# A change to a kernel

A Trainium2 kernel in raw Bass. Each change is traced through the code before it is run; then its result is given, and at the end why.

## The inputs

From the reference program:

~~~python
D_MODEL = 1024
BATCH = 1
SEQ = 256
DEPTH = 2
DEC_BATCH = 8
DEC_SEQ = 4
PAST_LEN = 2048
PAGE_SIZE = 128
N_MIXERS = 2
N_A_LAYERS = (DEPTH + 1) // 2
N_B_LAYERS = DEPTH // 2
D_RNN = D_MODEL
N_RG_BLOCKS = 16
RG_BLOCK = D_RNN // N_RG_BLOCKS
RG_CONV_W = 4
RG_C = 8.0
D_CONV = D_MODEL
CONF_CONV_W = 31
N_KEYS = 128
N_EXPERTS = N_KEYS * N_KEYS
N_RHEADS = 8
D_KEY = 256
D_HALF = D_KEY // 2
TOPK = 16
EXPERT_BLOCK = 128
EPS = 1e-6
kernel_name = 'hawk_conformer_peer_hybrid_step'
~~~

The reference program's inputs, by name, type and shape:

~~~text
x_prompt: float32 [1, 256, 1024]
x_sample: float32 [8, 4, 1024]
state_rglru_h: float32 [1, 8, 1024]
state_rglru_conv: float32 [1, 8, 3, 1024]
state_conformer_conv: float32 [1, 8, 30, 1024]
norm_mix: float32 [2, 1024]
norm_ffn: float32 [2, 1024]
norm_final: float32 [1024]
rg_w_in: float32 [1, 1024, 2048]
rg_conv_w: float32 [1, 4, 1024]
rg_conv_b: float32 [1, 1024]
rg_w_a: float32 [1, 16, 64, 64]
rg_b_a: float32 [1, 1024]
rg_w_i: float32 [1, 16, 64, 64]
rg_b_i: float32 [1, 1024]
rg_lambda: float32 [1, 1024]
rg_w_out: float32 [1, 1024, 1024]
cf_w_pw1: float32 [1, 1024, 2048]
cf_b_pw1: float32 [1, 2048]
cf_dw_w: float32 [1, 31, 1024]
cf_dw_b: float32 [1, 1024]
cf_ln_g: float32 [1, 1024]
cf_ln_b: float32 [1, 1024]
cf_w_pw2: float32 [1, 1024, 1024]
cf_b_pw2: float32 [1, 1024]
peer_w_q: float32 [2, 1024, 2048]
peer_sub_keys: float32 [2, 8, 2, 128, 128]
peer_u: float32 [2, 16384, 1024]
peer_v: float32 [2, 16384, 1024]
~~~

## The kernel

This version passes the check below. Parts that the changes do not touch are left out, as marked.

~~~python
from contextlib import ExitStack
import concourse.bass as bass
from concourse import mybir
ALU = mybir.AluOpType
ACT = mybir.ActivationFunctionType
AX_X = mybir.AxisListType.X
F32 = mybir.dt.float32
F32R = mybir.dt.float32r
BF16 = mybir.dt.bfloat16
U32 = mybir.dt.uint32
P = 128
D = 1024
CH = D // P
TP = 256
NSEQ, SL = 8, 4
# ... lines 16 to 22 stand in the diff
EPS = 1e-6
RG_C = 8.0
LOWEST = -3.0e38
DEPTH = 2
SLOTS = 4
LEAD = 3
# ... lines 29 to 31 left out
IN0, IN_N = 0, 16
OUT0, OUT_N = 16, 8
# ... lines 34 to 51 left out
LAYER = layer_slabs()
SLABS = len(LAYER)
TOTAL = DEPTH * SLABS
PASSES = 5
PASS_HALF = (0, 1, 0, 1, 0)
PASS_ENDS = [max(r for r, s in enumerate(LAYER) if s[0] == "V" and s[3] == p) for p in range(PASSES)]
PASS_STARTS = [min(r for r, s in enumerate(LAYER) if s[0] == "V" and s[3] == p) for p in range(PASSES)]
V_AT = [r for r, s in enumerate(LAYER) if s[0] == "V"]
V_INDEX = {r: i for i, r in enumerate(V_AT)}
# ... lines 61 to 66 stand in the diff
GATES = sum(GCH)
ROUTED = 76
def gate_schedule():
    at = []
    for b in range(4):
        kind = [(s[0], s[2] // HT * 2 + (s[2] % HT >= HS)) if s[0] in "UV" else None for s in LAYER]
        made = max(r for r, k in enumerate(kind) if k == ("U", b))
        first = ROUTED if b == 0 else made + 1
        last = min(r for r, k in enumerate(kind) if k == ("V", b)) - 4
        if b == 1:
            first = min(r for r, k in enumerate(kind) if k == ("V", 0))
        room = [1.5 if LAYER[r][0] == "V" else 2.3 for r in range(first, last + 1)]
        total, done, r = sum(room), 0.0, first - 1
        for c in range(GCH[b]):
            while done <= total * c / GCH[b] and r < last:
                r += 1
                done += room[r - first]
            at.append(r)
    return at
# ... lines 86 to 96 stand in the diff
SCORED = 9
TURN_AT = (72, 74)
EXP_AT = (54, 67, 73)
PICKS_AT = (73, 75)
COLS, _n = {}, 0
for _name, _w in (("norm_mix", 16), ("norm_ffn", 16), ("norm_final", 8), ("rg_conv_w", 32),
                  ("rg_conv_b", 8), ("rg_b_a", 8), ("rg_b_i", 8), ("rg_lambda", 8),
                  ("cf_b_pw1", 16), ("cf_dw_w", CF_W * 8), ("cf_dw_b", 8), ("cf_ln_g", 8),
# ... lines 105 to 110 left out
ZEXT = TP + CF_W - 1 + NSEQ * (SL + CF_W - 1)
ZEXT_S = TP + CF_W - 1
ZROW = SL + CF_W - 1
def build(nc, x0, stream, cols_d, keys_d, blocks_d, cstate_d, y_d, h_d, rgc_d, cfp_d, cfs_d):
    with ExitStack() as ctx:
        def sb(name, shape, dt=F32):
            return ctx.enter_context(nc.sbuf_tensor(name, shape, dt))
        def sem(name):
            return ctx.enter_context(nc.semaphore(name))
        x = sb("x", [P, CH, T])
        act_hi = sb("act_hi", [P, CH, T], F32R)
# ... lines 122 to 128 left out
        work = sb("work", [P, 8448])
# ... lines 130 to 133 left out
        ones = sb("ones", [P, P])
        rstd = sb("rstd", [P, T])
# ... lines 136 to 139 left out
        h_last = sb("h_last", [P, CH, 1 + NSEQ])
        rg_last = sb("rg_last", [P, CH, 1 + NSEQ, RG_W - 1])
        flat = hidden[:, :, :].rearrange("p a t -> p (a t)")
        def view(base, lo, *dims):
            n = 1
            for d in dims:
                n *= d
            v = base[:, lo:lo + n]
            names = "abcd"[:len(dims)]
            if len(dims) > 1:
                v = v.rearrange(f"p ({' '.join(names)}) -> p {' '.join(names)}",
                                **dict(zip(names, dims)))
            return v
        CT = CH * T
        gate = view(flat, 0, CH, T)
        xc = view(flat, CT, CH, T)
        r_h = view(flat, 2 * CT, CH, T)
        i_g = view(flat, 3 * CT, CH, T)
        a_g = view(flat, 4 * CT, CH, T)
        u_g = view(flat, 5 * CT, CH, T)
        ext = view(flat, 6 * CT, CH, EXT)
        z_ext = view(flat, 0, CH, ZEXT)
# ... lines 162 to 168 stand in the diff
        scores = [view(flat, SCORE_SLOT * T + u * GROUPS * KEYS, (GROUPS, GROUPS, 4)[u], KEYS) for u in range(3)]
        top_v = [view(flat, TOP_SLOT * T + u * GROUPS * TOPK, (GROUPS, GROUPS, 4)[u], TOPK) for u in range(3)]
        top_i = [view(flat, TOP_SLOT * T + TOPS + u * GROUPS * TOPK, (GROUPS, GROUPS, 4)[u], TOPK).bitcast(U32)
                 for u in range(3)]
        A, B, C, E = 0, 2304, 4352, 6400
        work_f = work[:, :]
        work_b = work[:, :].bitcast(BF16)
        sq = view(work_f, A, CH, T)
        keys = view(work_f, B, GROUPS, KEYS)
        blocks = view(work_f, C, 2, CH, P)
# ... lines 179 to 185 stand in the diff
        pos_ab = [view(work_f, E + 256, 2, h, TOPK).bitcast(U32) for h in (HEADS, HEADS, 2)]
        pos_f = [view(work_b, 2 * (E + 512), h, 2, TOPK) for h in (HEADS, HEADS, 2)]
        top_f = [view(work_b, 2 * (E + 640), 2 * h, TOPK, 2) for h in (HEADS, HEADS, 2)]
        hot = [view(work_b, 2 * C, 2 * h, TOPK, TOPK) for h in (HEADS, HEADS, 2)]
        iota_rep = view(work_b, 2 * (E + 896), KEYS, 2)
        picks_b = view(work_b, 2 * (E + 1024), 2, T)
        gate_terms = view(work_b, 2 * (E + 1312), TERMS, T)
        iota_a = view(work_b, 2 * (E + 1744), TOPK, TOPK)
# ... lines 194 to 200 left out
        ps = ctx.enter_context(nc.psum_tensor("ps", [P, 8, 512], F32))
        LIN, NORM, GBANK, ACC = 0, 2, 2, 4
        SMP_BANK = 7
# ... lines 204 to 207 left out
        lo_by_pool = sem("lo_by_pool")
        lo_by_dve = sem("lo_by_dve")
        slab_used = sem("slab_used")
        evacuated = [sem("evacuated_0"), sem("evacuated_1")]
        acc_done = sem("acc_done")
        loaded = sem("loaded")
        loaded_l = sem("loaded_l")
        consts_ready = sem("consts_ready")
        x_updated = sem("x_updated")
        sq_act = sem("sq_act")
        sq_dve = sem("sq_dve")
        summed = sem("summed")
        std_ready = sem("std_ready")
        src_ready = sem("src_ready")
        silu_ready = sem("silu_ready")
        act_hi_ready = sem("act_hi_ready")
# ... lines 224 to 241 left out
        gated = sem("gated")
        g_hi_ready = sem("g_hi_ready")
        g_lo_ready = sem("g_lo_ready")
        step = sem("step")
        glu_ready = sem("glu_ready")
# ... lines 247 to 252 stand in the diff
        block = ctx.enter_context(nc.Block())
        def pairs(v):
            return v.rearrange("p a (n two) -> p a n two", two=2)
        def per_token(v, shape):
            return v.rearrange("p (a two) -> p a two", two=2).unsqueeze(2).to_broadcast(shape)
        def of_token(v, t):
# ... lines 259 to 271 stand in the diff
        def block_of(r):
            e = LAYER[r][2]
            return 2 * (e // HT) + (e % HT >= HS)
        @block.sync
        def _(sp):
            sp.dma_start(x[:, :, :], x0).then_inc(loaded, 16)
            sp.dma_start(cols[:, :], cols_d).then_inc(loaded, 16)
            for n in range(TOTAL):
                if n >= SLOTS:
                    ready, count = lo_ready(n - SLOTS)
                    sp.wait_ge(ready, count)
                place = n // SLABS * SLABS + LAYER[n % SLABS][1]
                sp.dma_start(land[:, n % SLOTS, :], stream[place]).then_inc(landed[n % SLOTS], 16)
            for c in range(CH):
                sp.wait_ge(src_ready, SRC_FINAL + c + 1)
                sp.dma_start(y_d[:, c, :], sq[:, c, :]).then_inc(stored, 16)
            sp.wait_ge(stored, 16 * (CH + CF_STORES))
            sp.wait_ge(states_out, 32)
        @block.gpsimd
        def _(pool):
            nc.gpsimd.memset(ones[:, :], 1.0).then_inc(consts_ready, 1)
            nc.gpsimd.memset(ident[:, :], 0.0).then_inc(consts_ready, 1)
            nc.gpsimd.memset(blocks, 0.0).then_inc(consts_ready, 1)
            nc.gpsimd.iota(iota[:, :], pattern=[[1, KEYS]], base=0, channel_multiplier=0,
                           allow_small_or_imprecise_dtypes=True).then_inc(consts_ready, 1)
            pool.wait_ge(consts_ready, 4)
            nc.gpsimd.affine_select(out=ident[:, :], in_=ident[:, :], compare_op=ALU.not_equal,
# ... lines 299 to 305 stand in the diff
                                            ALU.subtract).then_inc(lo_by_pool, 1)
        @block.scalar
        def _(act):
            def tap_diagonals(c):
                for k in range(SIDE_TAPS):
                    if c:
# ... lines 312 to 317 stand in the diff
                m = n % SLOTS
                act.wait_ge(landed[m], 16 * (n // SLOTS) + 16)
                if n >= SLOTS:
                    act.wait_ge(slab_used, n - SLOTS + 1)
                nc.scalar.copy(w_hi[:, m, :], land[:, m, :]).then_inc(w_hi_ready, 1)
            def square(c, x_count):
                act.wait_ge(x_updated, x_count)
                nc.scalar.activation(sq[:, c, :], x[:, c, :], ACT.Square).then_inc(sq_act, 1)
            def root(n):
                act.wait_ge(summed, n + 1)
                nc.scalar.activation(rstd[:, :], ps[:, NORM, 0:T], ACT.Sqrt, bias=EPS,
                                     scale=1.0 / D).then_inc(std_ready, 1)
            def publish(ready, base):
                for c in range(CH):
                    act.wait_ge(ready, base + c + 1)
                    nc.scalar.copy(act_hi[:, c, :], sq[:, c, :]).then_inc(act_hi_ready, 1)
            def layer(L):
                base = L * SLABS
                use = L * USES
# ... lines 337 to 343 left out
                if L == 0:
                    for n in range(IN_N):
# ... lines 346 to 348 left out
                        if n < CH:
# ... lines 350 to 353 left out
                            ).then_inc(evacuated[n % 2], 1)
                        else:
                            nc.scalar.activation(gate[:, c, :], ps[:, LIN + n % 2, 0:T],
                                                 ACT.Gelu_apprx_tanh).then_inc(evacuated[n % 2], 1)
                    for c in range(CH):
                        for m, (dst, bias) in enumerate(((r_h, "rg_b_a"), (i_g, "rg_b_i"))):
                            act.wait_ge(block_done, 2 * c + m + 1)
                            nc.scalar.activation(dst[:, c, :], ps[:, NORM + m, 0:T], ACT.Sigmoid,
                                                 bias=col(bias, c)).then_inc(block_read, 1)
                    act.wait_ge(decay_ready, 1)
                    act.wait_ge(block_read, 2 * CH)
                    for c in range(CH):
                        nc.scalar.activation(a_g[:, c, :], r_h[:, c, :], ACT.Exp,
                                             scale=decay[:, 0, c:c + 1]).then_inc(lru_act, 1)
                        nc.scalar.activation(u_g[:, c, :], r_h[:, c, :], ACT.Tanh,
                                             scale=decay[:, 1, c:c + 1]).then_inc(lru_act, 1)
                    for half in range(2):
                        act.wait_ge(lru_dve, half + 1)
                        part = u_g[:, 4 * half:4 * half + 4, :]
                        nc.scalar.activation(part, part, ACT.Sqrt).then_inc(lru_act, 1)
                    publish(src_ready, SRC_LRU)
                else:
                    for n in range(IN_N):
                        split(base + IN0 + n + LEAD)
                        if n % 2:
                            tap_diagonals(n // 2)
                            continue
                        used(IN0 + n)
                        c = n // 2
                        if c >= 2:
# ... lines 384 to 416 stand in the diff
                        act.wait_ge(scored, SCORED * L + u + 1)
                        nc.scalar.copy(scores[u % 2][:, 4 * b:4 * b + 4, :].rearrange("p g k -> p (g k)"),
                                       ps[:, score_bank(u), :]).then_inc(scores_copied, 1)
                    if b == 3:
                        act.wait_ge(scored, SCORED * (L + 1))
                        nc.scalar.copy(scores[2].rearrange("p g k -> p (g k)"),
                                       ps[:, SMP_BANK, :]).then_inc(scores_copied, 1)
                for n in range(Q_N):
                    split(base + Q0 + n + LEAD)
                    if n % 4 == 1 and n > 1:
# ... lines 427 to 432 stand in the diff
                    kind = LAYER[r][0]
                    if r + 1 < SLABS and LAYER[r + 1][0] == "V":
                        v, b = V_INDEX[r + 1], block_of(r + 1)
                        ring = 2 * (v % 2)
                        if v >= 2:
                            act.wait_ge(slab_used, base + V_AT[v - 2] + 1)
                        elif L:
                            act.wait_ge(slab_used, base)
                        act.wait_ge(gated, GATES * L + GATE0[b] + GCH[b])
# ... lines 442 to 447 stand in the diff
                        if r == PICKS_AT[u]:
                            act.wait_ge(picks_turned, 2 * L + u + 1)
                            nc.scalar.copy(picks[:, :, u * P:u * P + P],
                                           ps[:, ACC + u, 0:3 * P].rearrange("p (k t) -> p k t", k=3)
# ... lines 452 to 457 left out
                    if kind == "U":
# ... lines 459 to 467 left out
                        nc.scalar.activation(hidden[:, e % HT, :], ps[:, LIN + U_INDEX[r] % 2, 0:T],
                                             ACT.Gelu_apprx_tanh).then_inc(evacuated[U_INDEX[r] % 2], 1)
            act.wait_ge(consts_ready, 3)
            act.dma_start(keys, keys_d[0]).then_inc(loaded_l, 16)
            for m in range(2):
                for b in range(2):
                    act.dma_start(blocks[64 * b:64 * b + 64, m, :, 64 * b:64 * b + 64],
                                  blocks_d[m, b]).then_inc(loaded_l, 16)
            for n in range(LEAD):
                split(n)
            act.wait_ge(decay_exp, 1)
            nc.scalar.activation(decay[:, 1, :], decay[:, 0, :], ACT.Exp).then_inc(decay_exp, 1)
# ... lines 480 to 499 stand in the diff
            def late_sum(n, early):
                if early:
                    pe.wait_ge(sq_dve, SQ_DVE[n])
                    for c in range(4, CH):
                        sum_chunk(c, c == 4, False)
                else:
                    for c in range(4):
                        pe.wait_ge(sq_act, SQ_ACT[n] - 3 + c)
                        mm = sum_chunk(c, False, c == 3)
                    mm.then_inc(summed, 1)
# ... lines 510 to 513 left out
            def linear(n, bank, read, count, published=None):
                ready, at = lo_ready(n)
                pe.wait_ge(ready, at)
                if count:
                    pe.wait_ge(read, count)
                for c in range(CH):
                    if published is not None:
                        pe.wait_ge(act_lo_ready, published * CH + c + 1)
                    mm = three_terms(ps[:, LIN + bank, 0:T], slice(c * P, c * P + P), n % SLOTS,
                                     act_hi[:, c, :], act_lo[:, c, :], c == 0, c == CH - 1)
                mm.then_inc(slab_used, 1)
            def v_slab(L, r):
                n, p, v = L * SLABS + r, LAYER[r][3], V_INDEX[r]
                first, last = r == PASS_STARTS[p], r == PASS_ENDS[p]
                ring, m = 2 * (v % 2), n % SLOTS
                ready, at = lo_ready(n)
                pe.wait_ge(ready, at)
# ... lines 531 to 535 left out
                if first or last:
                    for c in range(4):
# ... lines 538 to 540 left out
                        mm = term(1, c)
                        if last and c < 3:
                            mm.then_inc(acc_done, 1)
                    mm.then_inc(slab_used, 1)
                else:
                    for ii in range(2):
                        for c in range(4):
                            mm = term(ii, c)
                    mm.then_inc(slab_used, 1)
            def expand(L, b, c):
# ... lines 551 to 556 left out
                for t in range(GTOK[b]):
                    for k in range(TERMS):
                        mm = nc.tensor.matmul(ps[:, GBANK + g % 2, t * n:(t + 1) * n], of_token(j, t),
                                              of_token(terms[k], t), start=(k == 0), stop=(k == TERMS - 1))
                mm.then_inc(expanded, 1)
            def conv_taps(c):
                pe.wait_ge(glu_ready, c + 1)
                if c >= 2:
                    pe.wait_ge(taps_read, c - 1)
                for k in range(SIDE_TAPS):
                    pe.wait_ge(diag_ready, SIDE_TAPS * c + k + 1)
                    nc.tensor.matmul(ps[:, NORM + c % 2, 0:TP], diag[:, k, :], z_ext[:, c, k:k + TP],
                                     start=(k == 0), stop=(k == SIDE_TAPS - 1)).then_inc(tap_added, 1)
            def score(L, b):
                if b == 0:
                    pe.wait_ge(loaded_l, 16 * (5, 7)[L])
                for k in range(2):
                    pe.wait_ge(evacuated[k], L * USES + USE_Q + 2 * b + 2)
                for u in (2 * b, 2 * b + 1):
                    if u >= 5:
                        pe.wait_ge(scores_copied, SCORED * L + u - 4)
                    for g in range(4):
                        mm = nc.tensor.matmul(ps[:, score_bank(u), g * KEYS:(g + 1) * KEYS],
                                              q_t[:, 4 * b + g, (u % 2) * P:(u % 2) * P + P],
                                              keys[:, 4 * b + g, :], start=True, stop=True)
                    mm.then_inc(scored, 1)
                for g in range(4):
                    mm = nc.tensor.matmul(ps[32 * b:32 * b + 32, SMP_BANK, g * KEYS:(g + 1) * KEYS],
                                          q_t[:, 4 * b + g, TP:T], keys[:, 4 * b + g, :], start=True, stop=True)
                if b == 3:
                    mm.then_inc(scored, 1)
            def turn_picks(L, u):
                pe.wait_ge(picks_ready, 3 * L + u + 1)
                pe.wait_ge(scores_copied, SCORED * (L + 1))
                for kind in range(3):
                    mm = nc.tensor.transpose(ps[:, ACC + u, kind * P:kind * P + P], picks_tok[:, u, kind, :],
                                             ident[:, :])
                mm.then_inc(picks_turned, 1)
            def layer(L):
# ... lines 596 to 602 stand in the diff
                    linear(base + IN0 + n, n % 2, evacuated[n % 2], use + USE_IN + n // 2,
# ... lines 604 to 609 stand in the diff
                    pe.wait_ge(loaded_l, 16 * 5)
                    for c in range(CH):
                        pe.wait_ge(conv_done, c + 1)
                        for m in range(2):
                            if c:
                                pe.wait_ge(block_read, 2 * c + m - 1)
# ... lines 616 to 623 stand in the diff
                        linear(base + OUT0 + n, n, evacuated[n], use + USE_Q, PUB_OUT[L] if n == 0 else None)
                    else:
                        linear(base + OUT0 + n, n % 2, x_updated, L * X_ALL + n - 1)
                        pe.wait_ge(sq_act, SQ_ACT[sums] - CH + n - 1)
                        sum_chunk(n - 2, n == 2, False)
                for c in (CH - 2, CH - 1):
                    pe.wait_ge(sq_act, SQ_ACT[sums] - CH + c + 1)
                    mm = sum_chunk(c, False, c == CH - 1)
                mm.then_inc(summed, 1)
# ... lines 633 to 661 left out
        def _(dve):
            steps = [0]
            V = nc.vector
            def did(ins):
                steps[0] += 1
                ins.then_inc(step, 1)
            def settle():
                dve.wait_ge(step, steps[0])
            def invert(n):
                dve.wait_ge(std_ready, n + 1)
                did(V.reciprocal(rstd[:, :], rstd[:, :]))
                settle()
            def normed(n, name, c0):
                invert(n)
                for c in range(CH):
# ... lines 677 to 684 stand in the diff
            def decay_columns():
                lam, s, e = col("rg_lambda", 0, CH), decay[:, 0, :], decay[:, 1, :]
                t = [view(work_f, E + CH * k, CH) for k in range(5)]
                did(V.tensor_scalar(t[0], lam, -1.0, None, ALU.mult))
                settle()
                did(V.tensor_tensor(t[1], lam, t[0], ALU.max))
                settle()
                V.tensor_scalar(s, t[1], -1.0, None, ALU.mult).then_inc(decay_exp, 1)
# ... lines 693 to 714 left out
                V.tensor_scalar(decay[:, 1, :], t[3], RG_C, None, ALU.mult).then_inc(decay_ready, 1)
            def seqs(v):
                return v.rearrange("p (s w) -> p s w", s=NSEQ)
            def rg_mixer():
                for c in range(CH):
                    dve.wait_ge(evacuated[c % 2], USE_IN + c // 2 + 1)
                    for k in range(RG_W):
# ... lines 722 to 724 left out
                        for n, (dst, src) in enumerate(pairs):
                            if k == 0:
                                ins = V.tensor_scalar(dst, src, w, col("rg_conv_b", c), ALU.mult, ALU.add)
                            else:
                                ins = V.scalar_tensor_tensor(out=dst, in0=src, scalar=w, in1=dst,
                                                             op0=ALU.mult, op1=ALU.add)
                            if k == RG_W - 1 and n == 1:
                                ins.then_inc(conv_done, 1)
# ... lines 733 to 736 left out
                V.tensor_copy(rg_last[:, :, 0, :], ext[:, :, TP:EXT_S]).then_inc(states_ready, 1)
                for c in range(CH):
                    V.tensor_copy(rg_last[:, c, 1:, :],
                                  seqs(ext[:, c, EXT_S:EXT])[:, :, SL:]).then_inc(states_ready, 1)
# ... lines 741 to 745 left out
                for half in range(2):
# ... lines 747 to 750 left out
                    V.scalar_tensor_tensor(out=u_g[:, h4, :], in0=tmp[:, h4, :], scalar=1.0,
                                           in1=u_g[:, h4, :], op0=ALU.add,
                                           op1=ALU.mult).then_inc(lru_dve, 1)
# ... lines 754 to 757 left out
                for half in range(2):
# ... lines 759 to 771 left out
                    if half == 0:
                        dve.wait_ge(evacuated[0], USE_Q)
                        dve.wait_ge(evacuated[1], USE_Q)
                    settle()
                    for c in range(4 * half, 4 * half + 4):
                        V.tensor_tensor(sq[:, c, :], r_h[:, c, :], gate[:, c, :],
                                        ALU.mult).then_inc(src_ready, 1)
                publish(PUB_OUT[0])
                V.tensor_copy(h_last[:, :, 0:1], r_h[:, :, TP - 1:TP]).then_inc(states_ready, 1)
# ... lines 781 to 792 stand in the diff
                    V.scalar_tensor_tensor(out=z_ext[:, c, CF_W - 1:ZEXT_S], in0=ps[:, LIN + 1, 0:TP],
                                           scalar=b, in1=glu_gate[:, c % 2, 0:TP],
                                           op0=ALU.add, op1=ALU.mult).then_inc(glu_ready, 1)
                    V.scalar_tensor_tensor(
# ... lines 797 to 803 stand in the diff
                        "p (k c) -> p c k", c=CH)[:, c, :]
                    zs = z_ext[:, c, ZEXT_S:ZEXT]
# ... lines 806 to 843 stand in the diff
                    bias = 0.0 if L == 0 else col("cf_b_pw2", n)
# ... lines 845 to 851 stand in the diff
                V.tensor_tensor(w_lo[:, k, :], land[:, k, :], w_hi[:, k, :].bitcast(F32),
                                ALU.subtract).then_inc(lo_by_dve, 1)
            def first_level(L, u, g0):
                s, tv, ti = scores[u], top_v[u], top_i[u]
                four = range(g0, g0 + 4)
                for g in four:
                    ins = V.max(tv[:, g, 0:8], s[:, g, :])
                did(ins)
                settle()
                for g in four:
                    V.max_index(ti[:, g, 0:8], tv[:, g, 0:8], s[:, g, :])
                    ins = V.match_replace(s[:, g, :], tv[:, g, 0:8], s[:, g, :], LOWEST)
                did(ins)
                settle()
                for g in four:
                    ins = V.max(tv[:, g, 8:16], s[:, g, :])
                did(ins)
                settle()
                for g in four:
                    ins = V.max_index(ti[:, g, 8:16], tv[:, g, 8:16], s[:, g, :])
                did(ins)
            def second_level(L, u, next_lo):
# ... lines 874 to 880 left out
                ins = V.tensor_tensor(cd.rearrange("p h (a b) -> p h a b", a=TOPK),
                                      tv[:, :, 0, :].unsqueeze(3).to_broadcast([P, H, TOPK, TOPK]),
                                      tv[:, :, 1, :].unsqueeze(2).to_broadcast([P, H, TOPK, TOPK]), ALU.add)
                if u == 2:
                    ins.then_inc(tops_read, 1)
# ... lines 886 to 890 left out
                for part in halves:
                    for h in part:
                        ins = V.max(bs[:, h, 0:8], cd[:, h, :])
# ... lines 894 to 896 left out
                for part in halves:
                    for h in part:
                        ins = V.max_index(ps_[:, h, 0:8], bs[:, h, 0:8], cd[:, h, :])
                    next_lo()
                did(ins)
                for part in halves:
                    for h in part:
                        ins = V.match_replace(cd[:, h, :], bs[:, h, 0:8], cd[:, h, :], LOWEST)
# ... lines 905 to 913 left out
                V.tensor_tensor(out[:, 2, :].rearrange("p (h k) -> p h k", h=H), bs,
                                bs[:, :, 0:1].to_broadcast([P, H, TOPK]), ALU.subtract).then_inc(best_ready, 1)
# ... lines 916 to 990 left out
            def peer(L):
# ... lines 992 to 1030 left out
                made, applied = 0, 0
                first = lo_next[0] - base - LEAD
                for r in range(first, SLABS):
# ... lines 1034 to 1037 left out
                    if r + 1 < SLABS and LAYER[r + 1][0] == "V":
# ... lines 1039 to 1041 left out
                        V.tensor_tensor(g_lo[:, ring:ring + 2, :], hidden[:, slots_of(r + 1), :],
                                        g_hi[:, ring:ring + 2, :].bitcast(F32),
                                        ALU.subtract).then_inc(g_lo_ready, 1)
# ... lines 1045 to 1051 left out
                    if r == SLABS - 6:
                        dve.wait_ge(x_updated, X_ALL * L + X_OUT + 16)
                        V.tensor_tensor(sq[:, 4:8, :], x[:, 4:8, :], x[:, 4:8, :], ALU.mult).then_inc(sq_dve, 1)
                assert made == applied == GATES
            dve.wait_ge(loaded, 32)
            V.tensor_tensor(sq[:, 4:8, :], x[:, 4:8, :], x[:, 4:8, :], ALU.mult).then_inc(sq_dve, 1)
            did(V.memset(ext[:, :, 0:RG_W - 1], 0.0))
            state = col("state_conv", 0, 192).rearrange("p (c s k) -> p c s k", c=CH, s=NSEQ)
            for c in range(CH):
                did(V.tensor_copy(seqs(ext[:, c, EXT_S:EXT])[:, :, 0:RG_W - 1], state[:, c, :, :]))
            decay_columns()
            normed(SUM_MIX[0], "norm_mix", 0)
            publish(PUB_MIX[0])
            dve.wait_ge(consts_ready, 5)
            did(V.tensor_copy(iota_a, iota[:, 0:TOPK].unsqueeze(2).to_broadcast([P, TOPK, TOPK])))
            settle()
            rg_mixer()
# ... lines 1069 to 1079 stand in the diff
            peer(1)
            normed(SUM_FINAL, "norm_final", 0)
def _columns(v):
    return v.reshape(-1, CH, P).transpose(2, 0, 1).reshape(P, -1)
def _linear_slabs(w):
    return w.reshape(CH, P, -1, P).transpose(2, 1, 0, 3).reshape(-1, P, D)
# ... lines 1086 to 1091 left out
def kernel(**inputs):
# ... lines 1093 to 1097 left out
    first = list(range(CH))
# ... lines 1099 to 1137 left out
~~~

## The check

Each version is built for the chip and then run in the instruction-level simulator with its race detector on. The run must end, and the outputs must be finite and agree with the reference within bounds. A version can fail by a data race, a semaphore race, a deadlock, NaN or inf, wrong values, a read of memory that it has not written, or a refusal by the build. The simulator fills memory that was never written with NaN and refuses most reads of bytes that still belong to an earlier tile.

## Change 1, to the kernel above

~~~diff
--- before.py
+++ after.py
@@ -16,7 +16,7 @@
 TS = NSEQ * SL
 T = TP + TS
 RG_W, CF_W = 4, 31
-SIDE_TAPS = 18
+SIDE_TAPS = 15
 HEADS, KEYS, TOPK = 8, 128, 16
 GROUPS = 2 * HEADS
 PICKS = HEADS * TOPK
@@ -61,6 +61,7 @@
 U_INDEX = {r: i for i, r in enumerate(r for r, s in enumerate(LAYER) if s[0] == "U")}
 PAIRS = len(V_INDEX)
 POOL_END = 46
+BY_POOL = [n % SLABS < POOL_END and not SLABS + LEAD <= n < SLABS + OUT0 for n in range(TOTAL)]
 GTOK = (12, 16, 12, 16)
 GCH = [T // t for t in GTOK]
 GATE0 = [sum(GCH[:b]) for b in range(4)]
@@ -86,11 +87,11 @@
 ONEHOTS_AT = gate_schedule()
 USE_IN, USE_Q, USE_U, USES = 0, 8, 16, 80
 X_OUT, X_ALL = 8, 8 + 4 * PASSES
-SUM_MIX, SUM_FFN, SUM_MEAN, SUM_VAR, SUM_FINAL = (0, 2), (1, 5), 3, 4, 6
-SQ_ACT = {0: 1, 1: 9, 2: 13, 4: 14, 5: 22, 6: 26}
-SQ_DVE = {0: 1, 2: 2, 4: 3, 6: 4}
-SRC_MIX, SRC_LRU, SRC_FFN = (0, 3 * CH), CH, (2 * CH, 4 * CH + 3)
-SRC_CONV, SRC_CENTRED, SRC_SCALED, SRC_FINAL = 4 * CH + 1, 4 * CH + 2, 4 * CH + 3, 5 * CH + 3
+SUM_MIX, SUM_FFN, SUM_PIVOT, SUM_MEAN, SUM_VAR, SUM_FINAL = (0, 2), (1, 6), 3, 4, 5, 7
+SQ_ACT = {0: 1, 1: 9, 2: 13, 5: 21, 6: 29, 7: 33}
+SQ_DVE = {0: 1, 2: 2, 7: 3}
+SRC_MIX, SRC_LRU, SRC_FFN, SRC_FINAL = (0, 3 * CH), CH, (2 * CH, 4 * CH), 5 * CH
+PIVOT = 4
 PUB_MIX, PUB_OUT, PUB_FFN = (0, 3), (1, 4), (2, 5)
 CF_STORES = 1 + CH
 TERMS = 3
@@ -162,7 +163,9 @@
         cv = view(flat, CH * ZEXT, CH, T)
         sq_cf = view(flat, CH * ZEXT + CT, CH, T)
         glu_gate = view(flat, CH * ZEXT + 2 * CT, 2, T)
-        mean = view(flat, CH * ZEXT + 2 * CT + 2 * T, T)
+        pivot = view(flat, CH * ZEXT + 2 * CT + 2 * T, T)
+        mean = view(flat, CH * ZEXT + 2 * CT + 3 * T, T)
+        var = view(flat, CH * ZEXT + 2 * CT + 4 * T, T)
         Q_SLOT, TOP_SLOT, SCORE_SLOT = 16, 44, 48
         q_t = view(flat, Q_SLOT * T, GROUPS, T)
         TOPS = (2 * GROUPS + 4) * TOPK
@@ -179,7 +182,7 @@
         cstate = view(work_f, C, CH, NSEQ, CF_W - 1)
         conv_prod = view(work_f, E, NSEQ, SL, CF_W)
         diag = view(work_f, A, SIDE_TAPS, P)
-        cv_odd = view(work_f, C, TP)
+        cv_side = view(work_f, C, 2, 2, TP)
         cand = [view(work_f, A, h, TOPK * TOPK) for h in (HEADS, HEADS, 2)]
         best = [view(work_f, E, h, TOPK) for h in (HEADS, HEADS, 2)]
         pos = [view(work_f, E + 128, h, TOPK).bitcast(U32) for h in (HEADS, HEADS, 2)]
@@ -247,6 +250,11 @@
         diag_ready = sem("diag_ready")
         tap_added = sem("tap_added")
         taps_read = sem("taps_read")
+        side_ready = sem("side_ready")
+        cv_ready = sem("cv_ready")
+        centred = sem("centred")
+        var_ready = sem("var_ready")
+        scaled = sem("scaled")
         stored = sem("stored")
         states_ready = sem("states_ready")
         states_out = sem("states_out")
@@ -259,13 +267,9 @@
             return v[:, t // 2, :, t % 2]
         def col(name, c, n=1):
             return cols[:, COLS[name] + c:COLS[name] + c + n]
-        def by_pool(n):
-            return n % SLABS < POOL_END
         def lo_ready(n):
-            L, r = n // SLABS, n % SLABS
-            if by_pool(n):
-                return lo_by_pool, POOL_END * L + r + 1
-            return lo_by_dve, (SLABS - POOL_END) * L + r - POOL_END + 1
+            made = BY_POOL[:n + 1].count(BY_POOL[n])
+            return (lo_by_pool if BY_POOL[n] else lo_by_dve), made
         def slots_of(r):
             e = LAYER[r][2] % HT
             return slice(e, e + (1 if LAYER[r][0] == "U" else 2))
@@ -299,7 +303,7 @@
                                     fill=1.0, base=0, pattern=[[-1, P]],
                                     channel_multiplier=1).then_inc(consts_ready, 1)
             for n in range(TOTAL):
-                if by_pool(n):
+                if BY_POOL[n]:
                     k = n % SLOTS
                     pool.wait_ge(w_hi_ready, n + 1)
                     nc.gpsimd.tensor_tensor(w_lo[:, k, :], land[:, k, :], w_hi[:, k, :].bitcast(F32),
@@ -312,6 +316,27 @@
                         act.wait_ge(tap_added, SIDE_TAPS * (c - 1) + k + 1)
                     nc.scalar.activation(diag[:, k, :], ident[:, :], ACT.Copy,
                                          scale=col("cf_dw_w", k * CH + c)).then_inc(diag_ready, 1)
+            def side_taps(c):
+                act.wait_ge(glu_ready, c + 1)
+                if c >= 2:
+                    act.wait_ge(cv_ready, c - 1)
+                for s in range(2):
+                    k = SIDE_TAPS + s
+                    w, src = col("cf_dw_w", k * CH + c), z_ext[:, c, k:k + TP]
+                    if s:
+                        ins = nc.scalar.activation(cv_side[:, c % 2, s, :], src, ACT.Copy, scale=w)
+                    else:
+                        ins = nc.scalar.activation(cv_side[:, c % 2, s, :], src, ACT.Identity, scale=w,
+                                                   bias=col("cf_dw_b", c))
+                ins.then_inc(side_ready, 1)
+            def store_state(n):
+                if n == 0:
+                    act.wait_ge(evacuated[1], USES + USE_Q)
+                    act.dma_start(cfp_d, z_ext[:, :, ZEXT_S - (CF_W - 1):ZEXT_S]).then_inc(stored, 16)
+                elif n <= CH:
+                    c = n - 1
+                    act.dma_start(cfs_d[:, c], z_ext[:, c, ZEXT_S:ZEXT].rearrange(
+                        "p (s w) -> p s w", s=NSEQ)[:, :, SL:]).then_inc(stored, 16)
             def split(n):
                 if n >= TOTAL:
                     return
@@ -384,33 +409,33 @@
                             act.wait_ge(evacuated[1], use + USE_IN + c - 1)
                         nc.scalar.activation(glu_gate[:, c % 2, :], ps[:, LIN, 0:T], ACT.Sigmoid,
                                              bias=col("cf_b_pw1", CH + c)).then_inc(evacuated[0], 1)
-                    act.wait_ge(evacuated[1], use + USE_Q)
-                    act.dma_start(cfp_d, z_ext[:, :, ZEXT_S - (CF_W - 1):ZEXT_S]).then_inc(stored, 16)
+                        if c:
+                            side_taps(c - 1)
+                    side_taps(CH - 1)
+                    act.wait_ge(summed, SUM_PIVOT + 1)
+                    nc.scalar.activation(pivot, ps[:, ACC, 0:T], ACT.Copy,
+                                         scale=1.0 / (PIVOT * P)).then_inc(std_ready, 1)
                     for c in range(CH):
-                        act.dma_start(cfs_d[:, c], z_ext[:, c, ZEXT_S:ZEXT].rearrange(
-                            "p (s w) -> p s w", s=NSEQ)[:, :, SL:]).then_inc(stored, 16)
+                        act.wait_ge(centred, c + 1)
+                        nc.scalar.activation(sq_cf[:, c, :], cv[:, c, :], ACT.Square).then_inc(sq_act, 1)
                     act.wait_ge(summed, SUM_MEAN + 1)
-                    nc.scalar.activation(mean, ps[:, NORM, 0:T], ACT.Copy,
+                    nc.scalar.activation(mean, ps[:, ACC, 0:T], ACT.Copy,
                                          scale=1.0 / D).then_inc(std_ready, 1)
-                    act.wait_ge(src_ready, SRC_CENTRED)
-                    nc.scalar.activation(sq_cf[:, 0:4, :], cv[:, 0:4, :], ACT.Square).then_inc(sq_act, 1)
-                    root(SUM_VAR)
-                    act.wait_ge(src_ready, SRC_SCALED)
+                    act.wait_ge(var_ready, 1)
+                    nc.scalar.activation(rstd[:, :], var, ACT.Sqrt, bias=EPS).then_inc(std_ready, 1)
                     for c in range(CH):
+                        act.wait_ge(scaled, c + 1)
                         nc.scalar.activation(sq[:, c, :], cv[:, c, :], ACT.Silu,
                                              bias=col("cf_ln_b", c),
                                              scale=col("cf_ln_g", c)).then_inc(silu_ready, 1)
-                    publish(silu_ready, 0)
+                        act.wait_ge(silu_ready, c + 1)
+                        nc.scalar.copy(act_hi[:, c, :], sq[:, c, :]).then_inc(act_hi_ready, 1)
                 for n in range(OUT_N):
                     split(base + OUT0 + n + LEAD)
                     if n:
                         square(n - 1, X_ALL * L + n)
                 square(CH - 1, X_ALL * L + X_OUT)
                 root(SUM_FFN[L])
-                if L == 0:
-                    act.wait_ge(states_ready, 3 + CH)
-                    act.dma_start(h_d, h_last[:, :, :]).then_inc(states_out, 16)
-                    act.dma_start(rgc_d, rg_last[:, :, :, :]).then_inc(states_out, 16)
                 publish(src_ready, SRC_FFN[L])
                 def scores_out(b):
                     for u in (2 * b, 2 * b + 1):
@@ -427,6 +452,13 @@
                         scores_out(n // 4 - 1)
                     used(Q0 + n)
                     nc.scalar.copy(q_t[:, n, :], ps[:, LIN + n % 2, 0:T]).then_inc(evacuated[n % 2], 1)
+                    if L == 1:
+                        store_state(n)
+                    elif n == 0:
+                        act.wait_ge(states_ready, 3 + CH)
+                        act.dma_start(h_d, h_last[:, :, :]).then_inc(states_out, 16)
+                    elif n == 2:
+                        act.dma_start(rgc_d, rg_last[:, :, :, :]).then_inc(states_out, 16)
                 if L == 1:
                     act.wait_ge(stored, 16 * CF_STORES)
                 for r in range(UA0, SLABS):
@@ -442,6 +474,9 @@
                         nc.scalar.copy(g_hi[:, ring:ring + 2, :],
                                        hidden[:, slots_of(r + 1), :]).then_inc(g_hi_ready, 1)
                     split(base + r + LEAD)
+                    if r == PASS_STARTS[3] + 24 and L == 0:
+                        act.dma_start(keys, keys_d[1]).then_inc(loaded_l, 16)
+                        act.dma_start(cstate, cstate_d).then_inc(loaded_l, 16)
                     if r == UA0 + 1:
                         scores_out(3)
                     for u in range(2):
@@ -480,20 +515,17 @@
             act.wait_ge(loaded, 32)
             nc.scalar.activation(sq[:, 0:4, :], x[:, 0:4, :], ACT.Square).then_inc(sq_act, 1)
             layer(0)
-            act.dma_start(keys, keys_d[1]).then_inc(loaded_l, 16)
-            act.dma_start(cstate, cstate_d).then_inc(loaded_l, 16)
             layer(1)
             for c in range(4):
                 square(c, X_ALL * DEPTH - 3 + c)
             root(SUM_FINAL)
         @block.tensor
         def _(pe):
-            def column_sum(n, src, waits):
-                for s, v in waits:
-                    pe.wait_ge(s, v)
-                for c in range(CH):
-                    mm = nc.tensor.matmul(ps[:, NORM, 0:T], ones[:, :], src[:, c, :],
-                                          start=(c == 0), stop=(c == CH - 1))
+            def column_sum(src, ready, count, bank, chunks=CH):
+                for c in range(chunks):
+                    pe.wait_ge(ready, count + c + 1)
+                    mm = nc.tensor.matmul(ps[:, bank, 0:T], ones[:, :], src[:, c, :],
+                                          start=(c == 0), stop=(c == chunks - 1))
                 mm.then_inc(summed, 1)
             def sum_chunk(c, start, stop):
                 return nc.tensor.matmul(ps[:, NORM, 0:T], ones[:, :], sq[:, c, :], start=start, stop=stop)
@@ -596,7 +628,11 @@
                 base = L * SLABS
                 use = L * USES
                 if L == 0:
-                    column_sum(SUM_MIX[L], sq, ((sq_act, SQ_ACT[0]), (sq_dve, SQ_DVE[0])))
+                    pe.wait_ge(sq_act, SQ_ACT[0])
+                    pe.wait_ge(sq_dve, SQ_DVE[0])
+                    for c in range(CH):
+                        mm = sum_chunk(c, c == 0, c == CH - 1)
+                    mm.then_inc(summed, 1)
                 else:
                     late_sum(SUM_MIX[L], False)
                 for n in range(IN_N):
@@ -604,6 +640,8 @@
                            PUB_MIX[L] if n == 0 else None)
                     if L == 1 and n % 2 and n > 1:
                         conv_taps(n // 2 - 1)
+                    if L == 1 and n == 2 * PIVOT + 3:
+                        column_sum(cv, cv_ready, 0, ACC, PIVOT)
                 if L == 1:
                     conv_taps(CH - 1)
                 if L == 0:
@@ -616,8 +654,18 @@
                             nc.tensor.matmul(ps[:, NORM + m, 0:T], blocks[:, m, c, :], xc[:, c, :],
                                              start=True, stop=True).then_inc(block_done, 1)
                 else:
-                    column_sum(SUM_MEAN, cv, ((src_ready, SRC_CONV),))
-                    column_sum(SUM_VAR, sq_cf, ((sq_act, SQ_ACT[SUM_VAR]), (sq_dve, SQ_DVE[SUM_VAR])))
+                    for c in range(CH):
+                        pe.wait_ge(centred, c + 1)
+                        if c == 0:
+                            pe.wait_ge(std_ready, SUM_PIVOT + 1)
+                        mm = nc.tensor.matmul(ps[:, ACC, 0:T], ones[:, :], cv[:, c, :],
+                                              start=(c == 0), stop=(c == CH - 1))
+                        if c == CH - 1:
+                            mm.then_inc(summed, 1)
+                        pe.wait_ge(sq_act, SQ_ACT[SUM_VAR] - CH + c + 1)
+                        mm = nc.tensor.matmul(ps[:, ACC + 1, 0:T], ones[:, :], sq_cf[:, c, :],
+                                              start=(c == 0), stop=(c == CH - 1))
+                    mm.then_inc(summed, 1)
                 sums = SUM_FFN[L]
                 for n in range(OUT_N):
                     if n < 2:
@@ -677,8 +725,8 @@
                     V.scalar_tensor_tensor(out=sq[:, c, :], in0=x[:, c, :], scalar=col(name, c0 + c),
                                            in1=rstd[:, :], op0=ALU.mult,
                                            op1=ALU.mult).then_inc(src_ready, 1)
-            def publish(n):
-                for c in range(CH):
+            def publish(n, chunks=range(CH)):
+                for c in chunks:
                     dve.wait_ge(act_hi_ready, n * CH + c + 1)
                     V.tensor_tensor(act_lo[:, c, :], sq[:, c, :], act_hi[:, c, :].bitcast(F32),
                                     ALU.subtract).then_inc(act_lo_ready, 1)
@@ -781,12 +829,8 @@
                 V.tensor_copy(h_last[:, :, 1:],
                               r_h[:, :, TP:T].rearrange("p c (s w) -> p c s w", s=NSEQ)[:, :, :, SL - 1]
                               ).then_inc(states_ready, 1)
-            def add_taps(c):
-                dve.wait_ge(tap_added, SIDE_TAPS * (c + 1))
-                V.tensor_tensor(cv[:, c, 0:TP], ps[:, NORM + c % 2, 0:TP], cv[:, c, 0:TP],
-                                ALU.add).then_inc(taps_read if c < CH - 1 else src_ready, 1)
             def conformer():
-                for c in range(CH):
+                def glu(c):
                     dve.wait_ge(slab_used, SLABS + IN0 + 2 * c + 2)
                     dve.wait_ge(evacuated[0], USES + USE_IN + c + 1)
                     b = col("cf_b_pw1", c)
@@ -797,7 +841,11 @@
                         out=seqs(z_ext[:, c, ZEXT_S:ZEXT])[:, :, CF_W - 1:],
                         in0=seqs(ps[:, LIN + 1, TP:T]), scalar=b, in1=seqs(glu_gate[:, c % 2, TP:T]),
                         op0=ALU.add, op1=ALU.mult).then_inc(evacuated[1], 1)
-                    settle()
+                def tap(c, k, dst, add):
+                    return V.scalar_tensor_tensor(out=dst, in0=z_ext[:, c, k:k + TP],
+                                                  scalar=col("cf_dw_w", k * CH + c), in1=add,
+                                                  op0=ALU.mult, op1=ALU.add)
+                def conv(c):
                     dve.wait_ge(glu_ready, c + 1)
                     dve.wait_ge(evacuated[1], USES + USE_IN + c + 1)
                     wk = cols[:, COLS["cf_dw_w"]:COLS["cf_dw_w"] + CF_W * CH].rearrange(
@@ -806,38 +854,65 @@
                     for t in range(SL):
                         did(V.tensor_tensor(conv_prod[:, :, t, :], seqs(zs)[:, :, t:t + CF_W],
                                             wk.unsqueeze(1).to_broadcast([P, NSEQ, CF_W]), ALU.mult))
-                    sums = [cv[:, c, 0:TP], cv_odd]
-                    for k in range(SIDE_TAPS, CF_W):
-                        src, w = z_ext[:, c, k:k + TP], col("cf_dw_w", k * CH + c)
-                        dst = sums[(k - SIDE_TAPS) % 2]
-                        if k == SIDE_TAPS:
-                            did(V.tensor_scalar(dst, src, w, col("cf_dw_b", c), ALU.mult, ALU.add))
-                        elif k == SIDE_TAPS + 1:
-                            did(V.tensor_scalar(dst, src, w, None, ALU.mult))
-                        else:
+                    products = steps[0]
+                    dve.wait_ge(side_ready, c + 1)
+                    first, second = cv_side[:, c % 2, 0, :], cv_side[:, c % 2, 1, :]
+                    side = range(SIDE_TAPS + 2, SIDE_TAPS + 8)
+                    for k in side:
+                        dst = (first, second)[k % 2]
+                        if k - side[0] >= 2:
                             dve.wait_ge(step, steps[0] - 1)
-                            did(V.scalar_tensor_tensor(out=dst, in0=src, scalar=w, in1=dst,
-                                                       op0=ALU.mult, op1=ALU.add))
-                        if k == CF_W // 2 + SIDE_TAPS // 2:
-                            did(V.tensor_reduce(seqs(cv[:, c, TP:T]), conv_prod, AX_X, ALU.add))
+                        did(tap(c, k, dst, dst))
+                    dve.wait_ge(step, products)
+                    did(V.tensor_reduce(seqs(cv[:, c, TP:T]), conv_prod, AX_X, ALU.add))
+                    split_lo(SLABS + IN0 + 2 * c + 3 + LEAD)
+                    dve.wait_ge(tap_added, SIDE_TAPS * (c + 1))
+                    k = side[-1] + 1
+                    tap(c, k, cv[:, c, 0:TP], ps[:, NORM + c % 2, 0:TP]).then_inc(taps_read, 1)
+                    did(V.tensor_tensor(first, first, second, ALU.add))
+                    did(V.tensor_scalar(cv[:, c, TP:T], cv[:, c, TP:T], col("cf_dw_b", c), None, ALU.add))
+                    dve.wait_ge(taps_read, c + 1)
+                    for k in range(k + 1, CF_W):
+                        dst = (first, cv[:, c, 0:TP])[k % 2]
+                        dve.wait_ge(step, steps[0] - 1)
+                        did(tap(c, k, dst, dst))
                     settle()
-                    did(V.tensor_tensor(sums[0], sums[0], sums[1], ALU.add))
-                    did(V.tensor_scalar(cv[:, c, TP:T], cv[:, c, TP:T], col("cf_dw_b", c), None, ALU.add))
+                    V.tensor_tensor(cv[:, c, 0:TP], cv[:, c, 0:TP], first, ALU.add).then_inc(cv_ready, 1)
+                def centre(c):
+                    dve.wait_ge(std_ready, SUM_PIVOT + 1)
+                    dve.wait_ge(cv_ready, c + 1)
+                    V.tensor_tensor(cv[:, c, :], cv[:, c, :], pivot, ALU.subtract).then_inc(centred, 1)
+                split_lo(SLABS + IN0 + LEAD)
+                split_lo(SLABS + IN0 + 1 + LEAD)
+                glu(0)
+                for c in range(CH):
+                    split_lo(SLABS + IN0 + 2 * c + 2 + LEAD)
+                    if c < CH - 1:
+                        glu(c + 1)
+                    conv(c)
+                    if c > PIVOT:
+                        for k in range(3 * (c - PIVOT - 1), min(3 * (c - PIVOT), c + 1)):
+                            centre(k)
+                dve.wait_ge(std_ready, SUM_MEAN + 1)
+                did(V.tensor_tensor(var, mean, mean, ALU.mult))
+                settle()
+                dve.wait_ge(summed, SUM_VAR + 1)
+                V.scalar_tensor_tensor(out=var, in0=ps[:, ACC + 1, 0:T], scalar=1.0 / D, in1=var,
+                                       op0=ALU.mult, op1=ALU.subtract).then_inc(var_ready, 1)
+                def level(c):
+                    did(V.tensor_tensor(cv[:, c, :], cv[:, c, :], mean, ALU.subtract))
+                dve.wait_ge(centred, CH)
+                level(0)
+                level(1)
+                invert(SUM_VAR)
+                for c in range(CH):
+                    V.tensor_tensor(cv[:, c, :], cv[:, c, :], rstd[:, :], ALU.mult).then_inc(scaled, 1)
+                    if c + 2 < CH:
+                        level(c + 2)
+                    if c >= 2:
+                        publish(PUB_OUT[1], range(c - 2, c - 1))
                     settle()
-                    if c:
-                        add_taps(c - 1)
-                dve.wait_ge(taps_read, CH - 1)
-                add_taps(CH - 1)
-                dve.wait_ge(std_ready, SUM_MEAN + 1)
-                dve.wait_ge(src_ready, SRC_CONV)
-                V.tensor_tensor(cv, cv, mean.unsqueeze(1).to_broadcast([P, CH, T]),
-                                ALU.subtract).then_inc(src_ready, 1)
-                dve.wait_ge(src_ready, SRC_CENTRED)
-                V.tensor_tensor(sq_cf[:, 4:8, :], cv[:, 4:8, :], cv[:, 4:8, :], ALU.mult).then_inc(sq_dve, 1)
-                invert(SUM_VAR)
-                V.tensor_tensor(cv, cv, rstd[:, :].unsqueeze(1).to_broadcast([P, CH, T]),
-                                ALU.mult).then_inc(src_ready, 1)
-                publish(PUB_OUT[1])
+                publish(PUB_OUT[1], range(CH - 2, CH))
             def add_projection(L):
                 for n in range(OUT_N):
                     dve.wait_ge(slab_used, L * SLABS + OUT0 + n + 1)
@@ -845,7 +920,7 @@
                     V.scalar_tensor_tensor(out=x[:, n, :], in0=ps[:, LIN + n % 2, 0:T], scalar=bias,
                                            in1=x[:, n, :], op0=ALU.add, op1=ALU.add).then_inc(x_updated, 1)
             def split_lo(n):
-                if n >= TOTAL or by_pool(n):
+                if n >= TOTAL or BY_POOL[n]:
                     return
                 k = n % SLOTS
                 dve.wait_ge(w_hi_ready, n + 1)
@@ -1069,11 +1144,11 @@
             add_projection(0)
             peer(0)
             did(V.memset(z_ext[:, :, 0:CF_W - 1], 0.0))
+            normed(SUM_MIX[1], "norm_mix", CH)
+            publish(PUB_MIX[1])
             dve.wait_ge(loaded_l, 16 * 7)
             for c in range(CH):
                 did(V.tensor_copy(seqs(z_ext[:, c, ZEXT_S:ZEXT])[:, :, 0:CF_W - 1], cstate[:, c, :, :]))
-            normed(SUM_MIX[1], "norm_mix", CH)
-            publish(PUB_MIX[1])
             settle()
             conformer()
             add_projection(1)
~~~

### Trace

1. Hunks in order.
 - `SIDE_TAPS` goes 18→15; `diag` becomes 15*128 = 1920 floats.
 - `BY_POOL` table: slabs SLABS+3..SLABS+15 move from Pool to DVE. `lo_ready` counts from the table.
 - `SUM_*`, `SQ_*`, `SRC_*` are renumbered, and `SUM_PIVOT`=3 and `PIVOT`=4 are added.
 - Views `pivot`, `mean`, `var` in `flat`; `cv_side` at C.
 - New semaphores `side_ready`, `cv_ready`, `centred`, `var_ready`, `scaled`.
 - Scalar: `side_taps`, `store_state`, a new conformer tail, moved state stores and moved `keys`/`cstate` loads.
 - Tensor: `column_sum` waits per chunk; sums go to banks ACC (4) and ACC+1 (5).
 - Vector: `publish` takes chunks; the conformer is rewritten with `glu`, `conv`, `centre`, `level`; the L1 norm moves ahead of the `cstate` copies.

2. Space. ZEXT = 256+30+8*34 = 558, so `z_ext` is 0..4464, `cv` 4464..6768, `sq_cf` ..9072, `glu_gate` ..9648, `pivot` ..9936, `mean` ..10224, `var` ..10512. `flat` reaches past slot 48 (13824), so all fit. `cv_side` is 2*2*256 = 1024 floats at 4352..5376, clear of `conv_prod` at 6400 and on top of `cstate` (4352..6272). Could `side_taps(0)` overwrite `cstate` before it is read? It waits `glu_ready` 1, which comes after the `settle()` that follows the copies. Closed.

3. Slabs. Does DVE make every low part that Pool dropped? `split_lo` is called for offsets 3 and 4, then 2c+5 and 2c+6. c=0 gives 5, 6; c=2 gives 9, 10; c=5 gives 15, and 16 returns at `BY_POOL[n]`. All of 3..15 are made once, in order, matching the prefix count in `lo_ready`.

4. State stores. `store_state(0)` waits `evacuated[1]` ≥ USES+USE_Q = 88, reached after eight L1 IN evacuations. `q_t` starts at 16*288 = 4608, above the end of `z_ext` at 4464, so Q evacuation does not touch the bytes being stored. `act.wait_ge(stored, 16 * CF_STORES)` stands before the U loop writes `hidden`. For L0, `states_ready` 3+CH = 11 matches 1+8+1+1, and `h_last`/`rg_last` are separate tensors.

5. Early loads. `keys` and `cstate` are issued on the scalar queue at `PASS_STARTS[3] + 24`. Keys readers are finished: the scalar engine has already waited `scored` SCORED*(L+1). `cstate` overlies `hot`; the lines using `hot` are left out, so they are not judged. The counts 5 then 7 on `loaded_l` agree with both waits.

6. First conformer trips, L=1, base=SLABS.
 - Scalar n=0: `split(base+3)`, sigmoid 0.
 - n=1: `split(base+4)`, diagonals 0, over `sq`, whose low parts PE had awaited before slab 0 was used.
 - n=2: `split(base+5)`, sigmoid 1, then `side_taps(0)` on `glu_ready` 1.
 - DVE: `split_lo` 3 and 4, `glu(0)` on linear(1). Then c=0: `split_lo` 5, `glu(1)` on linear(3), `conv(0)`.
 - `conv(0)` needs `side_ready` 1 from scalar n=2 and `tap_added` 15 from `conv_taps(0)`, issued after linear(3).
 Everything is available, so the first trip runs.

7. Middle trip, c=3. `split_lo(base+11)` needs the split at scalar n=8, after diagonals 3, which need `conv_taps(2)`. `glu(4)` needs linear(9). `conv(3)` needs `conv_taps(3)` after linear(9) and side taps 3 at scalar n=8. `cv_ready` reaches 4. PE after linear(11) and `conv_taps(4)` runs `column_sum(cv, cv_ready, 0, ACC, PIVOT)` with waits 1..4, then raises `summed` to 4. The earlier sums are 0, 1, 2, so 4 is the pivot. PE is not stuck here.

8. Who turns that sum into `pivot`, and when? On scalar the order is: the `for n in range(IN_N)` loop, whose even trips end with `if c: side_taps(c - 1)`; then `side_taps(CH - 1)`; only then `act.wait_ge(summed, SUM_PIVOT + 1)` and the Copy with `.then_inc(std_ready, 1)`. `side_taps(7)` begins with `act.wait_ge(glu_ready, 8)`. So the fourth `std_ready` increment requires `glu_ready` ≥ 8.

9. Who raises `glu_ready` to 8? Only `glu(7)` on DVE. The DVE loop calls `glu(c + 1)` in trip c, so `glu(7)` belongs to trip c=6. In trip c=5 DVE runs `glu(6)` (count 7), then `conv(5)`, then tests `if c > PIVOT`: 5 > 4 is true. The range is `range(3 * 0, min(3, 6))` = 0, 1, 2, which is not empty. `centre(0)` starts with `dve.wait_ge(std_ready, SUM_PIVOT + 1)`, that is 4.

10. Is 4 already reached by something else? `std_ready` is raised once per sum: root 0, root 1 and the L1 mix root, and `invert(2)` waits for 3. The next increment in the printed scalar program is the pivot Copy. `mean` and the variance root come after it. So the value stands at 3 in trip c=5.

11. The cycle is: DVE `centre(0)` waits `std_ready` 4; scalar owes it after `side_taps(7)`, which waits `glu_ready` 8; DVE owes that in trip 6, behind `centre(0)`. Could the scalar queue pass the wait? The Trainium skill's PSUM page states that ScalarE and VectorE queues are strict FIFO, and the wait is in program order ahead of the Copy. PE cannot help: `conv_taps(7)` also waits `glu_ready` 8. Nothing else increments either semaphore. The stop does not depend on timing.

12. Remaining tail. Variance is E[(x-p)²] − mean², with `mean` read from bank 4 and bank 5 read after `summed` SUM_VAR+1. The in-place `level` waits `centred`, Silu waits `scaled`, and the copy into `act_hi` waits `silu_ready`. `SQ_ACT` 21 = 13+8 and 29 = 21+8 hold. `cv_side` reuse is guarded by `cv_ready` c-1. All of the tail past `centre(0)` is never reached.

13. Weighing: no earlier fault appears in the printed lines, and the hold in layer 1's trip c=5 is certain on every schedule. The forecast is a deadlock between scalar and vector, with `std_ready` at 3 and `glu_ready` at 7.

Verdict before the run: it deadlocks (chance of passing: 3 in 100).

### Result

The version failed with a data race.

~~~text
RaceCondition: Single-core race (core 0)
READ(work) without proper synchronization with prior op WRITE(work) which is DVE instruction #1470, but this READ is only synchronized with DVE instructions through #1468.
Prior Instruction I-30945 : DVE TensorScalarPtr wait:S[step]>=416 out=[dt.float32@work_set+4352:[[8448, 128], [1, 256]]] in=[dt.float32@hidden_set+22:[[18432, 128], [1, 256]], dt.float32@cols_set+296:[[656, 128], [1, 1]], dt.float32@work_set+4352:[[8448, 128], [1, 256]]] op0=AluOpType.mult reverse0=False op1=AluOpType.add reverse1=False apply_transpose=False is_tensor_scalar_addr=False is_scalar_tensor_tensor=True is_tensor_tensor_scan=False negate_second_output=False  update:S[step]++1
Current Instruction I-30952 : DVE TensorTensor out=[dt.float32@work_set+4352:[[8448, 128], [1, 256]]] in=[dt.float32@work_set+4352:[[8448, 128], [1, 256]], dt.float32@work_set+4608:[[8448, 128], [1, 256]]] op=AluOpType.add  update:S[step]++1
~~~

## Trying a fix

The current instruction reads and writes `first` (work 4352) and reads `second` (4608) at c=0. The prior write, DVE #1470, is tap k=22 into `first`. Its step wait covers k=20, #1468; k=21, #1469, wrote `second`. The later wait for `products` is older, so the change's new `first + second` lacks both. The following `tensor_scalar` likewise lacks the wait for the `tensor_reduce` whose output it reads. One `settle()` before the sum supplies all three; after the bank tap it still lets that tap go first. A second fault stands behind this one, so it is mended too: steps 8 to 11 hold. `centre(0)` in trip c=5 needs the pivot Copy, which waits behind `side_taps(7)` and so `glu(7)` of trip c=6. Issuing the Copy at scalar c = PIVOT + 2 breaks that cycle.

~~~diff
--- before.py
+++ after.py
@@ -412,8 +412,9 @@
                         if c:
                             side_taps(c - 1)
+                        if c == PIVOT + 2:
+                            act.wait_ge(summed, SUM_PIVOT + 1)
+                            nc.scalar.activation(pivot, ps[:, ACC, 0:T], ACT.Copy,
+                                                 scale=1.0 / (PIVOT * P)).then_inc(std_ready, 1)
                     side_taps(CH - 1)
-                    act.wait_ge(summed, SUM_PIVOT + 1)
-                    nc.scalar.activation(pivot, ps[:, ACC, 0:T], ACT.Copy,
-                                         scale=1.0 / (PIVOT * P)).then_inc(std_ready, 1)
                     for c in range(CH):
                         act.wait_ge(centred, c + 1)
@@ -870,4 +871,5 @@
                     k = side[-1] + 1
                     tap(c, k, cv[:, c, 0:TP], ps[:, NORM + c % 2, 0:TP]).then_inc(taps_read, 1)
+                    settle()
                     did(V.tensor_tensor(first, first, second, ALU.add))
                     did(V.tensor_scalar(cv[:, c, TP:T], cv[:, c, TP:T], col("cf_dw_b", c), None, ALU.add))
~~~

`settle()` covers taps 21 and 22 and the reduce. The pivot sum follows linear(11) on PE, ahead of linear(12), which the scalar trip c=6 needs anyway; its `side_taps(5)` needs only `glu(5)` and `cv_ready` 4. So `std_ready` reaches 4 without `glu(7)`, its count and order unchanged. The remaining risk is a fault first exposed later, such as the early `cstate` load over `hot`, whose use is left out. The printed tail shows none, so passing is likely. Chance of passing: 77 in 100.

The patched version passed the check.

The run confirms that both edits together clear the check; the patched version was not run on a chip. The `settle()` is a real order and cures the race. It gives up one overlap: `first + second` now also waits for the `tensor_reduce`, which only the next `tensor_scalar` needs. The earlier pivot Copy was not tested alone, so the run does not prove the deadlock. No further place to mend shows in the printed lines.

## Why change 1 failed

The message sets the rule: program order on DVE does not order a read after a write. Before the change a `settle()` between the tap loop and the sum supplied it; the rewrite keeps one before its last sum but puts none before the new `first + second`. The Trainium skill's VectorE page agrees that DRAIN gives no such safety, but says one intervening DVE op removed the measured staleness. Here the reduce, the low part made by `split_lo` and the PSUM tap intervene, so likely only the checker objects; no chip run is shown.

The trace in hindsight. The forecast of a failure was right, but it named the wrong fault. Step 6 quoted the waits between engines for `conv(0)` and closed with "Everything is available, so the first trip runs". It never counted `step` within DVE, and did not ask what orders one Vector instruction's read after another's write. Running `range(SIDE_TAPS + 2, SIDE_TAPS + 8)` would have shown six increments, with the last wait stopping two short of the final count, and then a sum that reads both destinations. Step 13's "no earlier fault appears in the printed lines" is therefore false. Step 7 traced the waits of `conv(3)` and passed over its `step` counts as well.

The deadlock of steps 8 to 11 holds on recount. The race at c=0 is met first, so no run shows the deadlock. The patched version does not have it, because it issues the pivot Copy in the scalar trip `c == PIVOT + 2`, after `side_taps(5)` and before `side_taps(6)`.

To carry over. When a change rewrites a chain of DVE instructions paced by `steps[0] - 1`, count the step value guaranteed at each later read, including the reader that merges both accumulators. Do this before tracing waits between engines, since a wait two short leaves the last two writes open.
